# A change to a kernel

A Trainium2 kernel in raw Bass. Each change is traced through the code before it is run; then its result is given, and at the end why.

## The inputs

From the reference program:

~~~python
D_MODEL = 1024
BATCH = 1
SEQ = 256
DEPTH = 1
DEC_BATCH = 8
DEC_SEQ = 1
PAST_LEN = 2048
PAGE_SIZE = 128
N_HEADS = 16
QK_NOPE = 64
QK_ROPE = 32
QK_DIM = QK_NOPE + QK_ROPE
V_HEAD = 64
Q_LORA = 384
KV_LORA = 256
ROPE_THETA = 10000.0
CONV_CH = 1024
CONV_WIDTH = 31
CONV_BUF = CONV_WIDTH - 1
D_FF = 2816
N_BRANCH = 2
N_MOD = 9
Q_BLOCK = 128
EPS = 1e-6
IN_COLS = Q_LORA + KV_LORA + QK_ROPE + 2 * CONV_CH + N_BRANCH * D_MODEL
kernel_name = 'hybrid_mla_conformer_conv_macaron_step'
~~~

The reference program's inputs, by name, type and shape:

~~~text
x_prompt: float32 [1, 256, 1024]
x_sample: float32 [8, 1, 1024]
c_prompt: float32 [1, 1024]
c_sample: float32 [8, 1024]
cache_kv_latent: float32 [160, 128, 256]
cache_k_rope: float32 [160, 128, 32]
state_conv: float32 [8, 30, 1024]
page_table: int32 [8, 16]
w_ada: float32 [1024, 9216]
b_ada: float32 [9216]
g_norm_ffn1: float32 [1024]
w_ffn1_in: float32 [1024, 5632]
w_ffn1_out: float32 [2816, 1024]
g_norm_mix: float32 [1024]
w_in: float32 [1024, 4768]
g_q_lat: float32 [384]
w_uq: float32 [384, 16, 96]
g_q_head: float32 [96]
g_kv_lat: float32 [256]
w_uk: float32 [256, 16, 64]
w_uv: float32 [256, 16, 64]
g_k_head: float32 [96]
w_attn_out: float32 [16, 64, 1024]
w_dw: float32 [31, 1024]
b_dw: float32 [1024]
g_conv_norm: float32 [1024]
b_conv_norm: float32 [1024]
w_conv_out: float32 [1024, 1024]
w_out: float32 [1024, 1024]
g_norm_ffn2: float32 [1024]
w_ffn2_in: float32 [1024, 5632]
w_ffn2_out: float32 [2816, 1024]
~~~

## The kernel

This version passes the check below. Parts that the changes do not touch are left out, as marked.

~~~python
from contextlib import ExitStack
import numpy as np
import concourse.bass as bass
from concourse import mybir
F32 = mybir.dt.float32
F32R = mybir.dt.float32r
I32 = mybir.dt.int32
ALU = mybir.AluOpType
ACT = mybir.ActivationFunctionType
AX_X = mybir.AxisListType.X
ds = bass.ds
P = 128
# ... lines 13 to 15 left out
NB = 8
T = SEQ + NB
NT = 3
TILES = [(0, 128), (128, 128), (256, NB)]
H = 16
NOPE, ROPE, VH = 64, 32, 64
QK = NOPE + ROPE
QL, KL = 384, 256
LAT = QL + KL + ROPE
# ... lines 25 to 47 left out
def constants():
# ... lines 49 to 53 left out
    half = ROPE // 2
    inv = np.float32(10000.0) ** (-np.arange(half, dtype=np.float32) / np.float32(half))
    for t, pos in enumerate([np.arange(128), np.arange(128, 256), np.full(128, PAST)]):
# ... lines 57 to 63 left out
class Own:
    def __init__(self, eng, sem):
        self.eng, self.sem, self.n, self.i, self.step = eng, sem, 0, None, 0
    def done(self, ins):
        ins.then_inc(self.sem, 1)
        self.n += 1
    def value(self):
        return self.n if self.i is None else self.i * self.step + self.n
    def wait(self):
        self.eng.wait_ge(self.sem, self.value())
    def loop(self, i, step):
        self.i, self.step, self.at = i, step, self.n
# ... lines 76 to 78 left out
def decoder_layer(nc, x, out):
    ctx = ExitStack()
    with ctx:
# ... lines 82 to 84 left out
        def sb(name, shape, dt=F32, at=None):
            size = 4 * int(np.prod(shape[1:]))
            size = (size + 31) // 32 * 32
            if at is None:
                at = base[0]
                base[0] += size
            assert at + size <= 229344, (name, at, size)
            return nc.alloc_sbuf_tensor_at(name, shape, dt, offset=at)
# ... lines 93 to 112 left out
        table = sb("table", [1, PAGES], I32)
        ident = const[:, C_ID:C_ID + P]
        W = base[0]
        wukH = sb("wukH", [P, 2, D], F32R, at=W)
        wukL = sb("wukL", [P, 2, D], F32R, at=W + 8192)
        wukF = sb("wukF", [P, 2, D], at=W + 16384)
        wukT = sb("wukT", [P, H // 2, KL], at=W + 16384)
        wuvF = sb("wuvF", [P, 2, D], at=W + 16384)
        yH = sb("yH", [P, KT, T], F32R, at=W)
        yL = sb("yL", [P, KT, T], F32R, at=W + 8448)
        Z = W + 24576
        zbuf = sb("zbuf", [P, KT, CW - 1 + T], at=Z)
        stbuf = sb("stbuf", [P, KT, NB, CW - 1], at=Z + 9408)
        oH = sb("oH", [P, KT, T], F32R, at=Z)
        oL = sb("oL", [P, KT, T], F32R, at=Z + 8448)
        X = Z + 17088
        o = X
        crow = sb("crow", [NS, D], at=o); o += 4096
        vrow = sb("vrow", [P, P], at=o); o += 512
        dwrow = sb("dwrow", [CW, D], at=o); o += 4096
        xrow = sb("xrow", [P, 2, D], at=o); o += 8192
        xsrow = sb("xsrow", [NB, D], at=o); o += 4096
        strow = sb("strow", [120, 2, D], at=o); o += 8192
        grow = sb("grow", [1, B_N], at=o); o += 3328
        arow = sb("arow", [P, 2, 256], at=o); o += 2048
        o = X
        aH = sb("aH", [P, FT, T], F32R, at=o); o += FT * T * 4
        aL = sb("aL", [P, FT, T], F32R, at=o); o += FT * T * 4
        sg = sb("sg", [P, 2, T], at=o); o += 2112
        a32 = sb("a32", [P, 2, T], at=o); o += 2112
        o = X
        lat = sb("lat", [P, NT, LAT], at=o)
# ... lines 145 to 151 stand in the diff
        krT = sb("krT", [P, 2, P], at=o + 12544)
        nsum = sb("nsum", [P, 2, NPG, H], at=o + 13568)
        krq = sb("krq", [P, NPG, ROPE], at=o + 15616)
        ssr = sb("ssr", [P, 2, NPG], at=o + 17664)
        o += 18624
# ... lines 157 to 162 stand in the diff
        fin = sb("fin", [P, NT, D], at=o)
        o += 32768
        qtok = sb("qtok", [P, NT, H, QK], at=o)
        sS = sb("sS", [P, 2, 384], at=o + 8192)
        pS = sb("pS", [P, 2, 384], at=o + 11264)
        pTs = sb("pTs", [P, 2, 384], at=o + 14336)
        zst = sb("zst", [CW - 1 + NB, D], at=o)
        ctmp = sb("ctmp", [P, 2, T], at=o)
        sqb = sb("sqb", [P, 2, D], at=o)
        kTH = sb("kTH", [P, 2, KL], F32R, at=o + 8192)
        kTL = sb("kTL", [P, 2, KL], F32R, at=o + 10240)
        S = sb("S", [P, 2, NPG + 1, H], at=o + 12288)
        Pr = sb("Pr", [P, 2, NPG + 1, H], at=o + 14464)
        qabs = sb("qabs", [P, NB, 2, H], at=o + 17408)
        o += 18432
        vtok = sb("vtok", [P, 2, D], at=o)
        olrow = sb("olrow", [H, NB, KL], at=o)
        o += 8192
        qaH = sb("qaH", [P, NB, 2, H], F32R, at=o); o += 1024
        qaL = sb("qaL", [P, NB, 2, H], F32R, at=o); o += 1024
        qbd = sb("qbd", [P, NB, 4, H], at=o); o += 2048
        snew = sb("snew", [NB, NB, H], at=o); o += 512
        kvn = sb("kvn", [NB, KL], at=o); o += 1024
        kvTn = sb("kvTn", [P, 2, NB], at=o); o += 64
        krTn = sb("krTn", [ROPE, NB], at=o); o += 32
        qnT = sb("qnT", [P, H // 2, NB], at=o); o += 256
        qrT = sb("qrT", [P, H, NB], at=o); o += 512
        olat = sb("olat", [P, 2, H, NB], at=o); o += 1024
        krope = sb("krope", [P, NT, ROPE], at=o); o += 384
        ss6 = sb("ss6", [P, 6], at=o); o += 32
        ri6 = sb("ri6", [P, 6], at=o); o += 32
        hss = sb("hss", [P, 6, H], at=o); o += 384
        hrs = sb("hrs", [P, 6, H], at=o); o += 384
        gqk = sb("gqk", [P, 1], at=o); o += 32
        gqkb = sb("gqkb", [NB, QK], at=o); o += 384
        nm = sb("nm", [P, 2, 2], at=o); o += 32
        ls = sb("ls", [P, 2, 2], at=o); o += 32
        rl = sb("rl", [P, 2, 2], at=o); o += 32
        mx = sb("mx", [P, 2, H], at=o); o += 128
        gmx = sb("gmx", [P, 2, H], at=o); o += 128
        lsum = sb("lsum", [P, 2, H], at=o); o += 128
# ... lines 204 to 210 stand in the diff
        memz = sem("memz")
        vec_ps, gain_ps, x_ps, st_ps = map(sem, ["vec_ps", "gain_ps", "x_ps", "st_ps"])
        vec_sb, gain_sb, x_sb, st_sb = map(sem, ["vec_sb", "gain_sb", "x_sb", "st_sb"])
        wukh_done, wukl_done = sem("wukh_done"), sem("wukl_done")
        arow_done, at_ps = sem("arow_done"), sem("at_ps")
        cs_pad, cs_hi, cs_lo, qah_done = sem("cs_pad"), sem("cs_hi"), sem("cs_lo"), sem("qah_done")
        kT_ps, kTH_done, kTL_done, kn_ps, knsq_done, knsum_done = map(
            sem, ["kT_ps", "kTH_done", "kTL_done", "kn_ps", "knsq_done", "knsum_done"])
        norm_sum, norm_root = sem("norm_sum"), sem("norm_root")
        w_in = [sem(f"w_in{k}") for k in range(4)]
        w_hi, w_lo, w_used = sem("w_hi"), sem("w_lo"), sem("w_used")
        g_free = sem("g_free")
        sq_done, ssq_ps, root_done, un_done, uh_done, u_ready = map(
            sem, ["sq_done", "ssq_ps", "root_done", "un_done", "uh_done", "u_ready"])
        sg_done, prod_done, ah_done = sem("sg_done"), sem("prod_done"), sem("ah_done")
        lat_sq, lat_root, lat_ready = sem("lat_sq"), sem("lat_root"), sem("lat_ready")
# ... lines 227 to 233 stand in the diff
        def read(eng, n):
            eng.wait_ge(*((use_act, BY_ACT[n]) if n in BY_ACT else (use_dve, BY_DVE[n])))
        latH_done, latL_done, zst_done, z_free = sem("latH_done"), sem("latL_done"), sem("zst_done"), sem("z_free")
        new_sb = sem("new_sb")
        ss6_set, tok_ready, tok_sq, tok_ss, tok_root, tok_done = map(
            sem, ["ss6_set", "tok_ready", "tok_sq", "tok_ss", "tok_root", "tok_done"])
        rest_sb = sem("rest_sb")
        sc_ps, masked, nmax, exp_done, pn_done, pT_ps, pT_sb, pv_ps, o_sb = map(
            sem, ["sc_ps", "masked", "nmax", "exp_done", "pn_done", "pT_ps", "pT_sb", "pv_ps", "o_sb"])
        kv2_in = [sem(f"kv2_in{g}") for g in range(8)]
        sc2_ps, s_sb, mx_done, gmx_done, sub_done, p_done, lsum_done = map(
            sem, ["sc2_ps", "s_sb", "mx_done", "gmx_done",
                  "sub_done", "p_done", "lsum_done"])
        pg_rel, ol_done, os_ps, os_sb = map(sem, ["pg_rel", "ol_done", "os_ps", "os_sb"])
        y_done, mean_ps, yc_done, ysq_done, var_ps, ysd_done, yn_done, ysilu_done, yh_done, yl_done = map(
            sem, ["y_done", "mean_ps", "yc_done", "ysq_done", "var_ps", "ysd_done", "yn_done",
                  "ysilu_done", "yh_done", "yl_done"])
        oh_done, ol2_done = sem("oh_done"), sem("ol2_done")
        mrg_done, mh_done, ml_done = sem("mrg_done"), sem("mh_done"), sem("ml_done")
        fin_ps, fin_sb = sem("fin_ps"), sem("fin_sb")
        own_act, own_dve, own_pool = sem("own_act"), sem("own_dve"), sem("own_pool")
        written = sem("written")
        zst_out = sem("zst_out")
        n_written = [0]
        block = ctx.enter_context(nc.Block())
        def wview(w):
            return w.rearrange("(k p) n -> p k n", p=P)
        @block.sync
        def _(sp):
            def chunk(q, k, src, n_k, width, first=False):
                if not first:
                    sp.wait_ge(w_lo, 4 * q + k - 3)
# ... lines 266 to 270 left out
            sp.wait_ge(memz, 1)
# ... lines 272 to 334 left out
            sp.wait_ge(lat_ready, NT)
            for t, (t0, n) in enumerate(TILES):
# ... lines 337 to 358 left out
            sp.wait_ge(rest_sb, 5)
# ... lines 360 to 369 left out
                        pg = page(NPG * b + p)
                        sp.dma_start(kv2[:, NPG * s + p, :],
                                     x["cache_kv_latent"][ds(pg, 1), :, :].rearrange("o p n -> p (o n)")
                                     ).then_inc(kv2_in[4 * s + g], 16)
                        sp.dma_start(kr2[:, s, p, :],
                                     x["cache_k_rope"][ds(pg, 1), :, :].rearrange("o p n -> p (o n)")
                                     ).then_inc(kv2_in[4 * s + g], 16)
            sample_pages(0, 0, True)
            sample_pages(0, 1, True)
            with sp.Fori(1, 4) as i:
                sample_pages(i, 0, False)
                sample_pages(i, 1, False)
            with sp.Fori(1, 4) as i:
                gate_quad(i)
            pair_stage(Q_AO, wview(x["w_attn_out"].rearrange("h d n -> (h d) n")), 0, 4)
            pair_stage(Q_CO, wview(x["w_conv_out"]), 0, 4)
            pair_stage(Q_WO, wview(x["w_out"]), 0, 4)
            ffn_in(Q_FFN2_IN, x["w_ffn2_in"])
            ffn_out(Q_FFN2_OUT, x["w_ffn2_out"])
            for t, (t0, n) in enumerate(TILES):
                sp.wait_ge(fin_sb, t + 1)
                if t < 2:
                    put(out["y_prompt"][0, t0:t0 + n, :], fin[0:n, t, :])
                else:
                    put(out["y_sample"].rearrange("b o n -> (b o) n"), fin[0:n, t, :])
            sp.wait_ge(written, n_written[0])
            sp.wait_ge(zst_out, 32)
        @block.gpsimd
        def _(pool):
            nc.gpsimd.memset(vrow[:, :], 0.0).then_inc(memz, 1)
            nc.gpsimd.memset(ones[:, :], 1.0).then_inc(memz, 1)
            nc.gpsimd.memset(epsc[:, :], EPS).then_inc(memz, 1)
            nc.gpsimd.memset(arow[:, :, :], 0.0)
            nc.gpsimd.memset(zbuf[:, :, 0:CW - 1], 0.0).then_inc(memz, 1)
            pool.wait_ge(tok_done, 5)
            nc.gpsimd.memset(qbd[:, :, :, :], 0.0).then_inc(memz, 1)
            pool.wait_ge(pv_ps, H)
            nc.gpsimd.memset(S[:, :, NPG, :], NEG).then_inc(memz, 1)
            for b in range(NB):
                pool.wait_ge(mx_done, b + 1)
                nc.gpsimd.partition_all_reduce(gmx[:, b % 2, :], mx[:, b % 2, :], P, bass.bass_isa.ReduceOp.max
                                               ).then_inc(gmx_done, 1)
        @block.scalar
        def _(act):
            own = Own(act, own_act)
            f = nc.scalar.activation
            def ahead(q, k, width=SLOT):
                act.wait_ge(w_used, 4 * q + k + 1)
                hi(q + 1, k, width)
            def hi(q, k, width):
                act.wait_ge(w_in[k], 16 * q + 16)
                f(wH[:, k, 0:width], raw[:, k, 0:width], ACT.Copy).then_inc(w_hi, 1)
            act.sem_inc(arow_done, 2)
            act.wait_ge(memz, 4)
            act.wait_ge(vec_ps, 1)
            f(csil[:, :, 0:NS], PS[:, 0, 0:KT * NS].rearrange("p (a b) -> p a b", b=NS), ACT.Silu).then_inc(cs_hi, 1)
            f(vecT[:, :], PS[:, 0, 72:72 + V_N], ACT.Copy)
            f(wdw[:, :, :].rearrange("p a b -> p (a b)"), PS[:, 0, 200:200 + KT * CW], ACT.Copy).then_inc(vec_sb, 1)
            act.wait_ge(cs_hi, 1)
            act.wait_ge(cs_pad, 1)
            f(csH[:, :, :], csil[:, :, :], ACT.Copy).then_inc(cs_hi, 1)
            for k in range(4):
                hi(0, k, SLOT)
            with act.Fori(0, 18) as j:
                for m in range(2):
                    for k in range(2):
                        ahead(Q_ADA + j, 2 * m + k)
                    act.wait_ge(at_ps, 2 * j + m + 1)
                    f(arow[0:NS, m, :], PS[0:NS, 4 * m, 0:256], ACT.Copy).then_inc(arow_done, 1)
            act.wait_ge(in_wuk, 16)
            f(wukH[:, :, :], wukF[:, :, :], ACT.Copy).then_inc(wukh_done, 1)
            act.wait_ge(st_ps, 1)
            for i in range(2):
                for j in range(2):
                    f(stbuf[:, 4 * j:4 * j + 4, 4 * i:4 * i + 4, :].rearrange("p f b t -> p f (b t)"),
                      PS[:, 4 + 2 * i + j, 0:480].rearrange("p (f c) -> p f c", f=4), ACT.Copy).then_inc(st_sb, 1)
            def prenorm(n):
# ... lines 447 to 451 left out
                f(uH[:, :, SEQ:T], u[:, :, SEQ:T], ACT.Copy).then_inc(uh_done, 1)
# ... lines 453 to 457 left out
            def gated_group(q, f0, func, halves):
                def go(j, b):
# ... lines 460 to 464 left out
                    if halves:
                        for m in range(2):
                            act.wait_ge(prod_done, f0 + 2 * j + m + 3)
                            f(aH[:, ds(2 * j + m, 1), :].rearrange("p o n -> p (o n)"), a32[:, m, :], ACT.Copy
# ... lines 469 to 490 left out
            for t in (2, 0, 1):
                n = TILES[t][1]
                own.wait()
                f(junk[0:n, 0:QL], PS[0:n, 2 * t, 0:QL], ACT.Square, scale=QL ** -0.5,
                  accum_out=ss6[0:n, 2 * t:2 * t + 1])
                own.done(f(junk[0:n, 512:512 + KL], PS[0:n, 2 * t + 1, 0:KL], ACT.Square, scale=KL ** -0.5,
                           accum_out=ss6[0:n, 2 * t + 1:2 * t + 2]))
            own.wait()
# ... lines 499 to 503 left out
            filled(act, 0)
            for j in range(2):
                f(latH[:, 3 + j, :], PS[:, j, 0:T], ACT.Copy).then_inc(latH_done, 1)
            for j in range(2):
                f(zst[:, 512 * j:512 * j + 512], PS[0:CW - 1 + NB, 2 + j, :], ACT.Copy).then_inc(zst_done, 1)
            filled(act, 1)
            for j in range(3):
                f(latH[:, j, :], PS[:, 4 + j, 0:T], ACT.Copy).then_inc(latH_done, 1)
            for t in range(NT):
                n = TILES[t][1]
                b = 2 * t
                filled(act, 2 + t // 2)
                i_ = f(ktok[t][0:n, :, 0:NOPE], PS[0:n, b:b + 2, :].rearrange("p a (h d) -> p (a h) d", d=NOPE),
                       ACT.Copy)
                i_.then_inc(tok_ready, 1)
            def head_sq(i, tok, n):
                act.wait_ge(tok_sq, i + 1)
                f(junk[0:n, 0:H * QK], tok, ACT.Square).then_inc(tok_ss, 1)
            def head_root(i, n):
                act.wait_ge(tok_root, 2 * i + 1)
                f(hss[0:n, i, :], hss[0:n, i, :], ACT.Sqrt, bias=epsc[0:n, :], scale=1.0 / QK).then_inc(tok_root, 1)
            for t in range(NT):
                n = TILES[t][1]
                head_sq(t, ktok[t][0:n, :, :], n)
                head_root(t, n)
            filled(act, 4)
            f(wukT[:, :, :].rearrange("p a b -> p (a b)"), PS[:, 0:4, :].rearrange("p a b -> p (a b)"),
              ACT.Copy).then_inc(use_act, 1)
            for t in range(2):
                filled(act, 5 + t)
                b = 4 * ((5 + t) % 2)
                f(kT[:, :, 128 * t:128 * t + 128], PS[0:QK, b:b + 4, :].rearrange("p a (h n) -> p (a h) n", n=128),
                  ACT.Copy).then_inc(use_act, 1)
            act.wait_ge(zst_out, 32)
            for n in range(6):
                ahead(Q_UQV + n // 4, n % 4)
                b = 4 * ((7 + n) % 2)
                for t in range(NT):
                    m = TILES[t][1]
                    i_ = f(qtok[0:m, t, :, :].rearrange("p h d -> p (h d)")[:, 256 * n:256 * n + 256],
                           PS[0:m, b + t, 0:256], ACT.Copy)
                i_.then_inc(use_act, 1)
            for n in range(2):
                ahead(Q_UQV + 1, 2 + n)
# ... lines 548 to 571 stand in the diff
                    act.wait_ge(pv_ps, hd - 1)
                f(pTs[:, hd % 2, :], PS[:, 2 + hd % 2, 0:384], ACT.Copy).then_inc(pT_sb, 1)
            for hd in range(H):
                s = hd % 2
                act.wait_ge(nmax, hd + 1)
                if hd >= 2:
                    act.wait_ge(pT_ps, hd - 1)
                    act.wait_ge(pn_done, hd - 1)
                f(pS[:, s, 0:128], sS[:, s, 0:128], ACT.Exp, bias=nm[:, s, 0:1], accum_out=ls[:, s, 0:1])
                f(pS[:, s, 128:384], sS[:, s, 128:384], ACT.Exp, bias=nm[:, s, 1:2], accum_out=ls[:, s, 1:2]
                  ).then_inc(exp_done, 1)
                if hd >= 1:
                    turned(hd - 1)
            turned(H - 1)
            def page_hi(pg, n):
                act.wait_ge(kT_ps, pg + 1)
                act.wait_ge(sc2_ps, pg + 7)
                if n % 4 == 0:
                    f(krT[:, (n // 4) % 2, :], PS[:, 0, KL:KL + P], ACT.Copy)
                f(kTH[:, n % 2, :], PS[:, n % 2, 0:KL], ACT.Copy).then_inc(kTH_done, 1)
            def page_sq(pg, n):
                act.wait_ge(kn_ps, pg + 1)
                act.wait_ge(knsum_done, pg + 1)
                f(sqb[:, n % 2, :], PS[:, 2 + 2 * (n % 2):4 + 2 * (n % 2), :], ACT.Square).then_inc(knsq_done, 1)
            def norm_roots(b, s):
                act.wait_ge(norm_sum, b + 1)
                f(nsum[:, s, :, :], nsum[:, s, :, :], ACT.Sqrt, bias=epsc[:, :], scale=1.0 / QK).then_inc(norm_root, 1)
            def probabilities(b, s):
                act.wait_ge(sub_done, b + 1)
                act.wait_ge(pg_rel, 4 * b + 4)
                f(Pr[:, s, :, :], S[:, s, :, :], ACT.Exp).then_inc(p_done, 1)
            def sequence(b, s, first=False, last=False):
# ... lines 604 to 612 left out
            act.sem_inc(knsq_done, 2)
# ... lines 614 to 622 left out
            f(olat[:, :, :, :], PS[:, 0, 0:256].rearrange("p (k b h) -> p k h b", k=2, b=NB), ACT.Copy
              ).then_inc(os_sb, 1)
            act.wait_ge(os_ps, 1)
            f(oT[:, :, SEQ:T], PS[:, 1, 0:64].rearrange("p (f b) -> p f b", b=NB), ACT.Copy).then_inc(os_sb, 1)
            for kt in range(KT):
# ... lines 628 to 631 left out
                f(oH[:, kt, :], oT[:, kt, :], ACT.Copy).then_inc(oh_done, 1)
# ... lines 633 to 650 left out
            for kt in range(KT):
                act.wait_ge(ysilu_done, kt + 1)
                f(yH[:, kt, :], u[:, kt, :], ACT.Copy).then_inc(yh_done, 1)
# ... lines 654 to 656 left out
            with act.Fori(0, 2) as j:
                for m in range(2):
# ... lines 659 to 661 left out
                    f(uH[:, ds(4 * j + 2 * m, 2), :], mrg[:, ds(4 * j + 2 * m, 2), :], ACT.Copy).then_inc(mh_done, 1)
# ... lines 663 to 669 left out
            for t in range(NT):
                n = TILES[t][1]
                act.wait_ge(fin_ps, t + 1)
                f(fin[0:n, t, :].rearrange("p (a b) -> p a b", a=2), PS[0:n, 2 * t:2 * t + 2, :], ACT.Copy
                  ).then_inc(fin_sb, 1)
        @block.vector
        def _(dve):
# ... lines 677 to 684 left out
            dve.sem_inc(kTL_done, 2)
            dve.sem_inc(knsum_done, 2)
            dve.sem_inc(g_free, 2)
            dve.sem_inc(prod_done, 2)
# ... lines 689 to 711 left out
            for n, (part, g) in enumerate(((CF1, V_G1), (CM, V_GM), (CF2, V_G2))):
# ... lines 713 to 718 left out
            own.wait()
            def prenorm(n):
# ... lines 721 to 723 left out
                own.wait()
# ... lines 725 to 727 left out
                own.wait()
                own.done(v.tensor_tensor(us, us, amod[:, n, :, 1:NS], ALU.mult))
                own.wait()
# ... lines 731 to 764 left out
            def residual(m, b, gate, g):
# ... lines 766 to 773 left out
                own.wait()
# ... lines 775 to 784 left out
            dve.sem_inc(ah_done, 2)
# ... lines 786 to 795 left out
            own.wait()
            def rotate(dst, src, t, n, heads):
                half = ROPE // 2
# ... lines 799 to 804 left out
                own.done(v.tensor_tensor(b_[:, :, 0:half], src[:, :, half:ROPE], bc(sin[:, 0:half]), ALU.mult))
                own.done(v.tensor_tensor(b_[:, :, half:ROPE], src[:, :, 0:half], bc(sin[:, half:ROPE]), ALU.mult))
                own.wait()
                return v.tensor_tensor(dst, a, b_, ALU.add)
            for i, t in enumerate((2, 0, 1)):
# ... lines 810 to 818 left out
                rotate(krope[0:n, t:t + 1, :], PS[0:n, 2 * t + 1, KL:KL + ROPE].unsqueeze(1), t, n, 1
                       ).then_inc(lat_ready, 1)
            dve.wait_ge(lat_ready, NT)
            own.done(v.tensor_copy(kvn[:, :], lat[0:NB, 2, QL:QL + KL]))
            with dve.Fori(0, 2) as i:
                for n in range(2):
# ... lines 825 to 834 left out
                    dve.sem_inc(g_free, 1)
# ... lines 836 to 842 left out
            own.wait()
            dve.sem_inc(use_dve, 1)
# ... lines 845 to 848 left out
            own.done(v.tensor_copy(krTn[:, :], PS[0:ROPE, 7, 0:NB]))
            dve.wait_ge(latL_done, 5)
            own.wait()
            dve.sem_inc(use_dve, 1)
            own.done(v.tensor_tensor(gqk[:, :], vecT[:, V_GQH:V_GQH + 1], vecT[:, V_GKH:V_GKH + 1], ALU.mult))
            own.done(v.tensor_tensor(gqkb[:, :], gbc[0:NB, B_GQH:B_GQH + QK], gbc[0:NB, B_GKH:B_GKH + QK], ALU.mult))
            own.wait()
            own.done(v.tensor_scalar(gqkb[:, :], gqkb[:, :], SCALE, None, ALU.mult))
            v.tensor_scalar(gqk[:, :], gqk[:, :], SCALE, None, ALU.mult).then_inc(rest_sb, 1)
            def head_norm(i, tok3, n, scale_tok=True):
                dve.wait_ge(tok_ss, i + 1)
                v.tensor_reduce(hss[0:n, i, :], junk[0:n, 0:H * QK].rearrange("p (h d) -> p h d", h=H),
                                AX_X, ALU.add).then_inc(tok_root, 1)
                dve.wait_ge(tok_root, 2 * i + 2)
                own.done(v.reciprocal(hrs[0:n, i, :], hss[0:n, i, :]))
                own.wait()
                if scale_tok:
                    return v.tensor_tensor(tok3, tok3, hrs[0:n, i, :].unsqueeze(2).to_broadcast([n, H, QK]), ALU.mult)
            for t in range(NT):
                n = TILES[t][1]
                dve.wait_ge(tok_ready, t + 1)
                own.done(v.tensor_copy(ktok[t][0:n, :, NOPE:QK], krope[0:n, t, :].unsqueeze(1).to_broadcast([n, H, ROPE])))
                own.wait()
                if t >= 1:
                    dve.sem_inc(use_dve, 1)
                dve.sem_inc(tok_sq, 1)
                i_ = head_norm(t, ktok[t][0:n, :, :], n, t < 2)
                if t < 2:
                    i_.then_inc(tok_done, 1)
            for n_ in range(6):
                ahead(Q_UQV + n_ // 4, n_ % 4)
            for n_ in range(2):
# ... lines 881 to 893 stand in the diff
                    own.done(i_)
                    own.wait()
                    own.done(v.tensor_tensor(qtok[0:n, t, :, :], qtok[0:n, t, :, :],
                                             gqkb[:, :].unsqueeze(1).to_broadcast([n, H, QK]), ALU.mult))
                    own.wait()
                    own.done(v.tensor_copy(qnrow[:, :, :], qtok[0:n, t, :, 0:NOPE]))
                    for r in range(4):
# ... lines 901 to 928 stand in the diff
                if hd >= 2:
                    dve.wait_ge(exp_done, hd - 1)
                v.tensor_tensor(sS[:, s, :], PS[:, s, 0:384], const[:, C_MASK:C_MASK + 384], ALU.add
                                ).then_inc(masked, 1)
                dve.wait_ge(masked, hd + 1)
                v.tensor_reduce(nm[:, s, 0:1], sS[:, s, 0:128], AX_X, ALU.max, negate=True)
                v.tensor_reduce(nm[:, s, 1:2], sS[:, s, 128:384], AX_X, ALU.max, negate=True).then_inc(nmax, 1)
            mask_max(0)
            for hd in range(H):
                s = hd % 2
                if hd + 1 < H:
                    mask_max(hd + 1)
                dve.wait_ge(exp_done, hd + 1)
                own.done(v.reciprocal(rl[:, s, :], ls[:, s, :]))
                own.wait()
                v.tensor_scalar(pS[:, s, 0:128], pS[:, s, 0:128], rl[:, s, 0:1], None, ALU.mult)
                v.tensor_scalar(pS[:, s, 128:384], pS[:, s, 128:384], rl[:, s, 1:2], None, ALU.mult
                                ).then_inc(pn_done, 1)
                if hd >= 2 and hd % 2 == 0:
                    dve.wait_ge(pv_ps, hd)
                    v.tensor_copy(oT[:, hd // 2 - 1, 0:SEQ], PS[:, 4 + (hd // 2 - 1) % 2, 0:SEQ]).then_inc(o_sb, 1)
            dve.wait_ge(pv_ps, H)
            v.tensor_copy(oT[:, H // 2 - 1, 0:SEQ], PS[:, 4 + (H // 2 - 1) % 2, 0:SEQ]).then_inc(o_sb, 1)
            def page_lo(pg, n):
                dve.wait_ge(kTH_done, pg + 1)
                v.tensor_tensor(kTL[:, n % 2, :], PS[:, n % 2, 0:KL], kTH[:, n % 2, :].bitcast(F32), ALU.subtract
                                ).then_inc(kTL_done, 1)
            def page_sum(pg, n, s):
                dve.wait_ge(knsq_done, pg + 3)
                v.tensor_reduce(nsum[:, s, n, :], sqb[:, n % 2, :].rearrange("p (h d) -> p h d", h=H),
                                AX_X, ALU.add).then_inc(knsum_done, 1)
            def raw_scores(b, s):
# ... lines 961 to 964 left out
            def rope_squares(b, s):
                kr = kr2[:, s, :, :]
                own.wait()
                own.done(v.tensor_tensor(krq[:, :, :], kr, kr, ALU.mult))
                own.wait()
                own.done(v.tensor_reduce(ssr[:, s, :], krq[:, :, :], AX_X, ALU.add))
            def norm_sums(b, s):
                own.wait()
# ... lines 973 to 976 left out
            def scores(b, s):
                dve.wait_ge(norm_root, b + 1)
                ns = nsum[:, s, :, :]
                own.done(v.reciprocal(ns, ns))
                own.done(v.tensor_copy(S[0:NB, s, NPG, :], snew[:, ds(b, 1), :].rearrange("p o h -> p (o h)")))
                own.wait()
                dve.wait_ge(s_sb, b + 2)
                own.done(v.tensor_tensor(S[:, s, 0:NPG, :], S[:, s, 0:NPG, :], ns, ALU.mult))
                own.wait()
                v.tensor_reduce(mx[:, s, :], S[:, s, :, :].rearrange("p j h -> p h j"), AX_X, ALU.max
                                ).then_inc(mx_done, 1)
# ... lines 988 to 996 left out
            def latent_out(b):
                dve.wait_ge(pg_rel, 4 * b + 12)
                own.wait()
                own.done(v.reciprocal(rden[:, :], PS[0:H, 7, KL:KL + 1]))
                own.wait()
                v.tensor_scalar(olrow[:, ds(b, 1), :].rearrange("p o n -> p (o n)"), PS[0:H, 7, 0:KL], rden[:, :], None,
                                ALU.mult).then_inc(ol_done, 1)
            def tap(f_, t):
# ... lines 1005 to 1007 left out
                own.wait()
# ... lines 1009 to 1012 left out
            def sequence(b, s, first=False, last=False):
                for n in range(NPG):
# ... lines 1015 to 1021 left out
                    if not first:
                        if n == 0:
                            norm_sums(b - 1, 1 - s)
                        if n == 1:
                            scores(b - 1, 1 - s)
# ... lines 1027 to 1036 left out
            dve.sem_inc(s_sb, 1)
            dve.sem_inc(p_done, 2)
            dve.sem_inc(ol_done, 1)
            dve.wait_ge(memz, 6)
# ... lines 1041 to 1050 left out
            scores(7, 1)
# ... lines 1052 to 1058 left out
            own.wait()
            own.done(v.tensor_reduce(ys, dtmp[:, :, :, :], AX_X, ALU.add))
            zn = dtmp[:, 0, :, 0:KT].rearrange("p b f -> p f b")
            own.wait()
            own.done(v.tensor_tensor(zn, zbuf[:, :, CW - 1 + SEQ:CW - 1 + T],
                                     wdw[:, :, CW - 1:CW].to_broadcast([P, KT, NB]), ALU.mult))
            own.wait()
            own.done(v.tensor_tensor(ys, ys, zn, ALU.add))
            own.wait()
# ... lines 1068 to 1070 left out
            dve.sem_inc(z_free, 1)
# ... lines 1072 to 1084 left out
            own.wait()
# ... lines 1086 to 1103 left out
            with dve.Fori(0, 2) as j:
                own.loop(j, 2)
                for m in range(2):
# ... lines 1107 to 1113 left out
                    own.wait()
# ... lines 1115 to 1131 left out
        def _(pe):
# ... lines 1133 to 1138 left out
            def pair(q, ks, kts, banks, mov, nk):
                for i, (dq, k) in enumerate(ks):
                    pe.wait_ge(w_lo, 4 * (q + dq) + k + 1)
                    k0, k1 = kts[i]
                    for m in range(2):
                        for kt in range(k0, k1):
                            c = slice((kt - k0) * 256 + 128 * m, (kt - k0) * 256 + 128 * m + 128)
# ... lines 1146 to 1148 left out
            pe.wait_ge(memz, 4)
# ... lines 1150 to 1156 left out
            pe.sem_inc(at_ps, 2)
            pe.wait_ge(vec_sb, 1)
            pe.wait_ge(cs_lo, 1)
            def mod_rows(j, m):
                pe.wait_ge(arow_done, 2 * j + m + 1)
                for i in range(2):
                    k = 2 * m + i
                    pe.wait_ge(w_lo, 4 * (Q_ADA + j) + k + 1)
                    for kt in range(4):
                        c = slice(256 * kt, 256 * kt + 256)
# ... lines 1167 to 1189 left out
            for kt in range(KT):
                if kt >= 4:
                    pe.wait_ge(x_sb, kt - 3)
                c = slice(P * kt, P * kt + P)
# ... lines 1194 to 1239 left out
            for kt in range(KT):
                q, k = Q_QKV + kt // 4, kt % 4
                pe.wait_ge(w_lo, 4 * q + k + 1)
                for t, (t0, n) in enumerate(TILES):
# ... lines 1244 to 1252 left out
            pe.wait_ge(lat_ready, NT)
# ... lines 1254 to 1257 left out
            for j in range(2):
                for t, (t0, n) in enumerate(TILES):
# ... lines 1260 to 1264 left out
            for j in range(3):
                for t, (t0, n) in enumerate(TILES):
                    tr(PS[:, 4 + j, t0:t0 + n], lat[0:n, t, 128 * j:128 * j + 128], ident[0:n, 0:n])
            tr(PS[0:ROPE, 7, 0:NB], krope[0:NB, 2, :], ident[0:NB, 0:NB]).then_inc(use_ps, 1)
            for t, (t0, n) in enumerate(TILES):
                if t == 0:
                    pe.wait_ge(wukl_done, 1)
                    pe.wait_ge(latL_done, 2)
                    read(pe, 0)
                if t == 2:
                    read(pe, 1)
# ... lines 1276 to 1283 left out
            read(pe, 2)
            for j in range(H // 2):
                for kt in range(2):
                    at = KL * j + 128 * kt
                    i_ = tr(PS[:, at // 512, at % 512:at % 512 + 128], wukF[:, kt, 128 * j:128 * j + 128], ident)
            i_.then_inc(use_ps, 1)
            def by_head(use, tok):
                b = 4 * (use % 2)
                for hd in range(H):
                    i_ = tr(PS[0:QK, b + hd // 4, 128 * (hd % 4):128 * (hd % 4) + 128], tok[:, hd, :], ident)
                i_.then_inc(use_ps, 1)
            for t in range(2):
                read(pe, 3 + t)
                pe.wait_ge(tok_done, t + 1)
                by_head(5 + t, ktok[t])
            pe.wait_ge(latL_done, 5)
            for n_ in range(6):
                q, k = Q_UQV + n_ // 4, n_ % 4
                read(pe, 5 + n_)
                pe.wait_ge(w_lo, 4 * q + k + 1)
                b = 4 * ((7 + n_) % 2)
                for t, (t0, n) in enumerate(TILES):
                    for kt in range(3):
                        i_ = product(PS[0:n, b + t, 0:256], (latH[:, kt, t0:t0 + n], latL[:, kt, t0:t0 + n]),
                                     (wH[:, k, 256 * kt:256 * kt + 256], wL[:, k, 256 * kt:256 * kt + 256]),
                                     kt == 0, kt == 2)
                i_.then_inc(w_used, 1)
            read(pe, 11)
            for n_ in range(2):
                pe.wait_ge(w_lo, 4 * (Q_UQV + 1) + 2 + n_ + 1)
                for t in range(2):
                    for kt in range(2):
                        c = slice(512 * kt, 512 * kt + 512)
                        i_ = product(PS[:, 4 + 2 * n_ + t, :],
# ... lines 1318 to 1336 stand in the diff
                for hd in range(H):
                    a = slice(64 * (hd % 2), 64 * (hd % 2) + 64)
                    at = 64 * kt + NB * (hd // 2)
# ... lines 1340 to 1351 stand in the diff
                    pe.wait_ge(masked, hd - 1)
                mm(PS[:, b, 0:128], qT[:, hd, 0:128], kT[:, hd, 0:128], start=True, stop=True)
                mm(PS[:, b, 128:384], qT[:, hd, 128:256], kT[:, hd, :], start=True, stop=True).then_inc(sc_ps, 1)
            def turn_probs(hd):
                b = 2 + hd % 2
                pe.wait_ge(pn_done, hd + 1)
                if hd >= 2:
                    pe.wait_ge(pT_sb, hd - 1)
                for j in range(3):
                    c = slice(128 * j, 128 * j + 128)
                    i_ = tr(PS[:, b, c], pS[:, hd % 2, c], ident)
                i_.then_inc(pT_ps, 1)
            def values(hd):
                b = 4 + (hd // 2) % 2
                a = slice(64 * (hd % 2), 64 * (hd % 2) + 64)
                vc = slice(VH * hd, VH * hd + VH)
                pe.wait_ge(pT_sb, hd + 1)
                if hd % 2 == 0 and hd >= 4:
                    pe.wait_ge(o_sb, hd // 2 - 1)
                mm(PS[a, b, 0:SEQ], vtok[:, 0, vc], pTs[:, hd % 2, 0:SEQ], start=True, stop=False)
                mm(PS[a, b, 128:SEQ], vtok[:, 1, vc], pTs[:, hd % 2, SEQ:384], start=False, stop=True
                   ).then_inc(pv_ps, 1)
# ... lines 1374 to 1382 stand in the diff
            values(H - 1)
            def turn(use, s, n, pg):
                if n % 4 == 0:
                    pe.wait_ge(kv2_in[4 * s + n // 4], 128 * use + 128)
                pe.wait_ge(kTL_done, pg + 1)
                if n % 4 == 0:
                    tr(PS[:, 0, KL:KL + P], kr2[:, s, n:n + 4, :].rearrange("p a b -> p (a b)"), ident)
                tr(PS[:, n % 2, 0:128], kv2[:, NPG * s + n, 0:128], ident)
                tr(PS[:, n % 2, 128:256], kv2[:, NPG * s + n, 128:256], ident).then_inc(kT_ps, 1)
            def keys(b, n, pg):
                s = n % 2
                pe.wait_ge(kTL_done, pg + 3)
                pe.wait_ge(knsq_done, pg + 1)
                for c in range(2):
                    for kt in range(2):
                        a = slice(128 * kt, 128 * kt + 128)
                        w = slice(512 * c, 512 * c + 512)
                        i_ = product(PS[:, 2 + 2 * s + c, :], (kTH[:, s, a], kTL[:, s, a]),
                                     (wukH[:, kt, w], wukL[:, kt, w]), kt == 0, kt == 1)
                i_.then_inc(kn_ps, 1)
                if n == 0:
                    pe.wait_ge(s_sb, b + 1)
                if n % 4 == 0:
                    mm(PS[:, 6, H * n:H * n + 4 * H], krT[:, (n // 4) % 2, :],
                       qbd[:, ds(b, 1), :, :].rearrange("p o j h -> p (o j h)"), start=True, stop=False)
                for kt in range(2):
                    a = slice(128 * kt, 128 * kt + 128)
                    i_ = product(PS[:, 6, H * n:H * n + H], (kTH[:, s, a], kTL[:, s, a]),
                                 (qaH[:, ds(b, 1), kt, :].rearrange("p o h -> p (o h)"),
                                  qaL[:, ds(b, 1), kt, :].rearrange("p o h -> p (o h)")),
                                 False, kt == 1 and n % 4 == 3)
                i_.then_inc(sc2_ps, 1)
# ... lines 1415 to 1452 left out
            for hd in range(H):
                a = slice(64 * (hd % 2), 64 * (hd % 2) + 64)
# ... lines 1455 to 1480 left out
            for t, (t0, n) in enumerate(TILES):
# ... lines 1482 to 1488 left out
OUTPUTS = [("y_prompt", (1, SEQ, D)), ("y_sample", (NB, 1, D)), ("kv_latent_prompt", (1, SEQ, KL)),
           ("k_rope_prompt", (1, SEQ, ROPE)), ("conv_state_prompt", (1, CW - 1, D)),
           ("kv_latent_sample", (NB, 1, KL)), ("k_rope_sample", (NB, 1, ROPE)),
# ... lines 1492 to 1504 left out
~~~

## The check

Each version is built for the chip and then run in the instruction-level simulator with its race detector on. The run must end, and the outputs must be finite and agree with the reference within bounds. A version can fail by a data race, a semaphore race, a deadlock, NaN or inf, wrong values, a read of memory that it has not written, or a refusal by the build. The simulator fills memory that was never written with NaN and refuses most reads of bytes that still belong to an earlier tile.

## Change 1, to the kernel above

~~~diff
--- before.py
+++ after.py
@@ -145,7 +145,7 @@
         latH = sb("latH", [P, LT, T], F32R, at=o + 8064)
         latL = sb("latL", [P, LT, T], F32R, at=o + 8064 + 5280)
         ropet = sb("ropet", [P, 2, H, ROPE], at=o + 8064)
-        qnrow = sb("qnrow", [NB, H, NOPE], at=o + 8064)
+        qnrow = sb("qnrow", [NB, H, NOPE], at=o + 12160)
         oT = sb("oT", [P, KT, T], at=o)
         mrg = sb("mrg", [P, KT, T], at=o + 8448)
         kr2 = sb("kr2", [P, 2, NPG, ROPE], at=o + 8448)
@@ -157,6 +157,7 @@
         qT = sb("qT", [QK, H, SEQ], at=o)
         kT = sb("kT", [QK, H, SEQ], at=o + 16384)
         ktok = [sb(f"ktok{t}", [P, H, QK], at=a) for t, a in enumerate([o, o + 6144, o + 16384])]
+        qr4 = sb("qr4", [NB, H, 4, ROPE], at=o)
         kv2 = sb("kv2", [P, 2 * NPG, KL], at=o)
         sig = sb("sig", [P, 2 * KT, T], at=o)
         dtmp = sb("dtmp", [P, KT, NB, CW - 1], at=o)
@@ -204,7 +205,6 @@
         rden = sb("rden", [H, 1], at=o); o += 32
         tmp8 = sb("tmp8", [P, 2, NB], at=o); o += 64
         junk = u[:, :, :].rearrange("p a b -> p (a b)")
-        qr4 = junk[0:NB, 0:2048].rearrange("p (h r d) -> p h r d", h=H, r=4)
         PS = ctx.enter_context(nc.psum_tensor("PS", [P, 8, 512], F32))
         in_vec, in_gain, in_wuk, in_x, in_st, in_wuv = map(
             sem, ["in_vec", "in_gain", "in_wuk", "in_x", "in_st", "in_wuv"])
@@ -227,7 +227,7 @@
         use_ps = sem("use_ps")
         use_act, use_dve = sem("use_act"), sem("use_dve")
         FILLED = {n: i + 1 for i, n in enumerate([0, 1, 2, 3, 4, 5, 6, 14, 15, 16, 17, 18])}
-        BY_ACT = {n: i + 1 for i, n in enumerate([4, 5, 6, 7, 8, 9, 10, 11, 12, 13, 14, 15, 17])}
+        BY_ACT = {n: i + 1 for i, n in enumerate([4, 5, 6, 7, 8, 9, 10, 11, 12, 13, 15, 17, 18])}
         BY_DVE = {n: i + 1 for i, n in enumerate([0, 1, 2, 3])}
         def filled(eng, n):
             eng.wait_ge(use_ps, FILLED[n])
@@ -548,24 +548,25 @@
             for t in range(2):
                 i_ = f(vtok[:, t, :].rearrange("p (c n) -> p c n", c=2), PS[:, 4 + t:8:2, :], ACT.Copy)
             i_.then_inc(use_act, 1)
-            for t in range(NT):
+            for i, t in enumerate((2, 0, 1)):
                 n = TILES[t][1]
-                head_sq(NT + t, qtok[0:n, t, :, :].rearrange("p h d -> p (h d)"), n)
-                head_root(NT + t, n)
+                if t == 1:
+                    filled(act, 15)
+                    for m in range(2):
+                        i_ = f(qabs[:, :, :, m:H:2],
+                               PS[:, 4 + m, 0:128].rearrange("p (k h b) -> p b k h", k=2, h=H // 2), ACT.Copy)
+                    i_.then_inc(use_act, 1)
+                    act.wait_ge(use_act, BY_ACT[15])
+                    f(qaH[:, :, :, :], qabs[:, :, :, :], ACT.Copy).then_inc(qah_done, 1)
+                head_sq(NT + i, qtok[0:n, t, :, :].rearrange("p h d -> p (h d)"), n)
+                head_root(NT + i, n)
             for t in range(2):
-                filled(act, 14 + t)
+                filled(act, 17 + t)
                 if t == 0:
                     act.wait_ge(rest_sb, 1)
-                b = 4 * ((14 + t) % 2)
+                b = 4 * ((17 + t) % 2)
                 f(qT[:, :, 128 * t:128 * t + 128], PS[0:QK, b:b + 4, :].rearrange("p a (h n) -> p (a h) n", n=128),
                   ACT.Copy, scale=gqk[0:QK, :]).then_inc(use_act, 1)
-            filled(act, 17)
-            for m in range(2):
-                i_ = f(qabs[:, :, :, m:H:2], PS[:, 4 + m, 0:128].rearrange("p (k h b) -> p b k h", k=2, h=H // 2),
-                       ACT.Copy)
-            i_.then_inc(use_act, 1)
-            act.wait_ge(use_act, BY_ACT[17])
-            f(qaH[:, :, :, :], qabs[:, :, :, :], ACT.Copy).then_inc(qah_done, 1)
             def turned(hd):
                 act.wait_ge(pT_ps, hd + 1)
                 if hd >= 2:
@@ -881,13 +882,25 @@
                 ahead(Q_UQV + 1, 2 + n_)
             for n_ in range(7, 14):
                 read(dve, n_)
-            for t in range(NT):
+            def samples_q():
+                filled(dve, 14)
+                own.done(v.tensor_copy(qnT[:, :, :], PS[:, 0, 0:64].rearrange("p (a b) -> p a b", b=NB)))
+                own.done(v.tensor_copy(qrT[:, :, :], PS[:, 0, 64:192].rearrange("p (a b) -> p a b", b=NB)))
+                own.wait()
+                dve.sem_inc(rest_sb, 1)
+                dve.wait_ge(memz, 5)
+                for j in range(4):
+                    a = slice(32 * j, 32 * j + 32)
+                    own.done(v.tensor_copy(qbd[a, :, j, :].rearrange("p b h -> p h b"), qrT[a, :, :]))
+                own.wait()
+                dve.sem_inc(rest_sb, 1)
+            for i, t in enumerate((2, 0, 1)):
                 n = TILES[t][1]
                 part = qtok[0:n, t, :, NOPE:QK]
                 own.done(rotate(part, part, t, n, H))
                 own.wait()
                 dve.sem_inc(tok_sq, 1)
-                i_ = head_norm(NT + t, qtok[0:n, t, :, :], n)
+                i_ = head_norm(NT + i, qtok[0:n, t, :, :], n)
                 if t < 2:
                     i_.then_inc(tok_done, 1)
                 else:
@@ -901,28 +914,19 @@
                         own.done(v.tensor_copy(qr4[:, :, r, :], qtok[0:n, t, :, NOPE:QK]))
                     own.wait()
                     dve.sem_inc(tok_done, 1)
-            filled(dve, 16)
-            own.done(v.tensor_copy(qnT[:, :, :], PS[:, 0, 0:64].rearrange("p (a b) -> p a b", b=NB)))
-            own.done(v.tensor_copy(qrT[:, :, :], PS[:, 0, 64:192].rearrange("p (a b) -> p a b", b=NB)))
-            own.wait()
-            dve.sem_inc(rest_sb, 1)
-            dve.wait_ge(memz, 5)
-            for j in range(4):
-                a = slice(32 * j, 32 * j + 32)
-                own.done(v.tensor_copy(qbd[a, :, j, :].rearrange("p b h -> p h b"), qrT[a, :, :]))
-            own.wait()
-            dve.sem_inc(rest_sb, 1)
+                if t == 0:
+                    samples_q()
             dve.wait_ge(qah_done, 1)
             v.tensor_tensor(qaL[:, :, :, :], qabs[:, :, :, :], qaH[:, :, :, :].bitcast(F32), ALU.subtract
                             ).then_inc(rest_sb, 1)
-            filled(dve, 18)
+            filled(dve, 16)
             own.done(v.tensor_tensor(snew[:, :, :], PS[0:NB, 0, 0:128].rearrange("p (b h) -> p b h", b=NB),
                                      hrs[0:NB, 2, :].unsqueeze(1).to_broadcast([NB, NB, H]), ALU.mult))
             own.wait()
+            dve.sem_inc(rest_sb, 1)
             own.done(v.tensor_tensor(snew[:, :, :], snew[:, :, :],
                                      const[0:NB, C_NEW:C_NEW + 128].rearrange("p (b h) -> p b h", b=NB), ALU.add))
             own.wait()
-            dve.sem_inc(rest_sb, 1)
             def mask_max(hd):
                 s = hd % 2
                 dve.wait_ge(sc_ps, hd + 1)
@@ -1318,19 +1322,15 @@
                                      (latH[:, 3 + kt, 128 * t:128 * t + 128], latL[:, 3 + kt, 128 * t:128 * t + 128]),
                                      (wH[:, 2 + n_, c], wL[:, 2 + n_, c]), kt == 0, kt == 1)
                 i_.then_inc(w_used, 1)
-            for t in range(2):
-                read(pe, 12 + t)
-                pe.wait_ge(tok_done, 3 + t)
-                by_head(14 + t, qtok[:, t, :, :])
-            read(pe, 14)
-            pe.wait_ge(tok_done, 5)
+            read(pe, 12)
+            pe.wait_ge(tok_done, 3)
             for j in range(H // 2):
                 tr(PS[:, 0, NB * j:NB * j + NB], qnrow[:, 2 * j:2 * j + 2, :].rearrange("p a d -> p (a d)"), ident[0:NB, 0:NB])
             for hd in range(H):
                 i_ = tr(PS[:, 0, 64 + NB * hd:64 + NB * hd + NB],
                         qr4[:, hd, :, :].rearrange("p r d -> p (r d)"), ident[0:NB, 0:NB])
             i_.then_inc(use_ps, 1)
-            read(pe, 15)
+            read(pe, 13)
             pe.wait_ge(rest_sb, 2)
             read(pe, 4)
             for kt in range(2):
@@ -1340,12 +1340,17 @@
                     i_ = mm(PS[:, 4 + hd % 2, at:at + NB], wukT[a, hd // 2, 128 * kt:128 * kt + 128], qnT[a, hd // 2, :],
                             start=True, stop=True)
             i_.then_inc(use_ps, 1)
-            read(pe, 17)
+            read(pe, 15)
             for kt in range(2):
                 mm(PS[0:NB, 0, 0:128], kvTn[:, kt, :], qabs[:, :, kt, :], start=(kt == 0), stop=False)
             mm(PS[0:NB, 0, 0:128], krTn[:, :], qrT[0:ROPE, :, :].rearrange("p h b -> p b h"), start=False, stop=True
                ).then_inc(use_ps, 1)
-            pe.wait_ge(rest_sb, 5)
+            for t in range(2):
+                if t == 1:
+                    pe.wait_ge(rest_sb, 5)
+                pe.wait_ge(tok_done, 4 + t)
+                by_head(17 + t, qtok[:, t, :, :])
+            read(pe, 18)
             def scores(hd):
                 b = hd % 2
                 if hd >= 2:
@@ -1374,9 +1379,10 @@
             pe.sem_inc(sc2_ps, 8)
             pe.sem_inc(pg_rel, 8)
             scores(0)
+            scores(1)
             for hd in range(H):
-                if hd + 1 < H:
-                    scores(hd + 1)
+                if hd + 2 < H:
+                    scores(hd + 2)
                 turn_probs(hd)
                 if hd >= 1:
                     values(hd - 1)
~~~

### Trace

1. The hunks in order.
 - Hunk 1 moves `qnrow` from `o + 8064` to `o + 12160` (SBUF).
 - Hunk 2 adds `qr4` as its own SBUF tensor at the base of `qT`/`ktok0`/`kv2`. Hunk 3 drops the old `qr4` view of `junk`.
 - Hunk 4 renumbers `BY_ACT` (semaphore `use_act`): 14 goes out and 18 comes in.
 - Hunk 5 (ACT) changes the tile order to (2, 0, 1), moves the `qabs`/`qaH` copies in front of tile 1's squares, and makes the two `qT` copies uses 17 and 18.
 - Hunk 6 (DVE) adds `samples_q` and the new tile order, indexing `hss`/`hrs` by `NT + i`.
 - Hunk 7 (DVE) calls `samples_q` at `t == 0`, filters on use 16 for `snew`, and moves one `rest_sb` increment.
 - Hunks 8 and 9 (PE) put the sample transposes first (uses 14 to 16) and the head transposes last (17, 18).
 - Hunk 10 (PE) issues `scores` two heads ahead.

2. `qnrow` at its new place: does it hit `ropet`? `ropet` takes 2·16·32·4 = 4096 bytes, 8064 to 12160. `qnrow` takes 16·64·4 = 4096 bytes, 12160 to 16256. They are disjoint. It does cover the end of `latH` (8064 to 13344) and part of `latL` (13344 to 18624). Their last readers are the PE products of uses 7 to 13. Before the writes, DVE runs `for n_ in range(7, 14): read(dve, n_)`, whose last wait is `use_act` at 10. ACT raises that after copying use 13's result out of PSUM. Closed by that line.

3. `qr4` at its new place: 16·4·32·4 = 8192 bytes, so it covers all of `ktok0` (6144 bytes) and the start of `ktok1`. Who may still read those? PE's `by_head(5 + t, ktok[t])`, for uses 5 and 6. ACT copies `kT` from them under `filled(act, 5 + t)`, and `use_act` at 10 comes later on ACT. The DVE copies into `qr4` stand behind the same `read(dve, 13)`. The later overwrite by `qT` waits for `filled(act, 17)`, which PE raises after its transposes of `qr4`. Closed.

4. The use counts. `FILLED` gives 14→8, 15→9, 16→10, 17→11, 18→12, and PE now raises `use_ps` in exactly that order. `BY_ACT` gives 13→10, 15→11, 17→12, 18→13. ACT's increments after use 13 come in the order `qabs`, `qT` t=0, `qT` t=1: 11, 12, 13. The tables agree with the code. `read(pe, 13)`, `read(pe, 15)` and `read(pe, 18)` all resolve through `BY_ACT`.

5. Banks. Use 14 and use 16 take bank 0, use 15 takes banks 4 and 5, use 17 starts at 4·(17 % 2) = 4, and use 18 starts at 0. Use 17 overwrites banks 4 and 5 after `read(pe, 15)`. Use 18 overwrites bank 0, last read by DVE for `snew`, after `pe.wait_ge(rest_sb, 5)`. The moved `rest_sb` increment follows `own.wait()` on that read, so the read is complete. Uses are ordered.

6. `tok_done` under the new order, counted by hand. The keys give 1 and 2 (`if t < 2: i_.then_inc(tok_done, 1)`). In the query loop, t=2 with i=0 gives 3 through `dve.sem_inc(tok_done, 1)`. Tile t=0 with i=1 gives 4. Tile t=1 with i=2 gives 5. PE waits for 3 before use 14, then for 4 and 5. These agree with the DVE order.

7. `rest_sb`: `gqk` gives 1, `samples_q` gives 2 and 3, `qaL` gives 4, `snew` gives 5. PE's wait for 2 before use 15 needs only the first increment in `samples_q`, which stands before `dve.wait_ge(memz, 5)`. So use 15 can start.

8. That `memz` wait has moved from after the whole tile loop to inside it. Who raises `memz` to 5? The GpSimd block is printed whole: `vrow`, `ones`, `epsc` and `zbuf` give 1 to 4. Then comes `pool.wait_ge(tok_done, 5)`, followed by the `qbd` memset, which gives 5. No hunk alters those lines.

9. Question: is `tok_done` 5 reachable before DVE needs `memz` 5? DVE executes the loop as t=2 (3), t=0 (4), then `if t == 0: samples_q()`. Inside it:
 - `filled(dve, 14)` passes, because PE had `tok_done` 3.
 - The copies to `qnT` and `qrT` run and `rest_sb` becomes 2.
 - `dve.wait_ge(memz, 5)` sees 4.
 The fifth `tok_done` increment is attached to `head_norm` of t=1, the next iteration on this same DVE stream, and it cannot issue past the wait. The pool sees 4 < 5 and does not memset `qbd`. Each waits for the other.

10. Could an unseen increment break the cycle? A hidden credit on `tok_done` would already have disturbed PE's `pe.wait_ge(tok_done, t + 1)` for the keys, where the count must start at zero for the ordering to hold. The before version reaches 5 with the five printed increments, and there DVE asked for `memz` 5 only after all five. The printed lines leave no other source for either semaphore.

11. The other engines at the stall. PE issues uses 15 and 16 if their inputs arrive. Use 15 needs `rest_sb` 2, which holds. ACT passes `filled(act, 15)`, writes `qabs` and `qaH`, then blocks in `head_sq(5, ...)` on `tok_sq` 6, which DVE would raise for t=1. PE does use 16, then `by_head(17, ...)` with `tok_done` 4, and stops at `rest_sb` 5. SP stops at `sp.wait_ge(rest_sb, 5)`. No engine can free the pair. The Trainium skill's hang page names an unsatisfiable set of semaphore waits as a usual cause of a hang at kernel level.

12. `scores` two ahead, briefly: for hd=2, called in trip 0, PE waits for `masked` 1. DVE raises that from `mask_max(0)`, which needs only `sc_ps` 1. PE's `turn_probs(0)` follows. No new cycle shows there, and the run never gets that far.

13. Weighing. The moved SBUF tensors, the use tables and the banks close on printed lines. The cycle between DVE's wait for `memz` 5 and the pool's wait for `tok_done` 5 depends on no timing: it is met on every schedule, in the second trip of the query loop. The accesses before it show no race. The forecast is that the run stops there and does not end.

Verdict before the run: it deadlocks (chance of passing: 2 in 100).

### Result

The version deadlocked.

~~~text
DeadlockException: Deadlock detected!
simulate(): machine quiescent with 23 timeline(s) still parked — deadlock:
  core 0 I-2288: parked on SemWait { wait: SyncWait { sync_type: semaphore, id: 164, ant_name: Some("tok_done"), wait_mode: sem_ge_imm, wait_value: Some(5), wait_reg: None }, receive_overhead_ns: 35 }
  core 0 I-2876: parked on SemWait { wait: SyncWait { sync_type: semaphore, id: 161, ant_name: Some("tok_sq"), wait_mode: sem_ge_imm, wait_value: Some(6), wait_reg: None }, receive_overhead_ns: 8 }
  core 0 I-4788: parked on SemWait { wait: SyncWait { sync_type: semaphore, id: 106, ant_name: Some("memz"), wait_mode: sem_ge_imm, wait_value: Some(5), wait_reg: None }, receive_overhead_ns: 7 }
[cut]
~~~

## Trying a fix

Step 9 found this fault: the parked `tok_done` 5 is the pool's wait, `memz` 5 is DVE's in `samples_q`, and `tok_sq` 6 is ACT's `head_sq(5, ...)` of step 11. The pool's threshold must fall to a count DVE has already given, 3.

~~~diff
--- before.py
+++ after.py
@@ -402,5 +402,5 @@
             nc.gpsimd.memset(arow[:, :, :], 0.0)
             nc.gpsimd.memset(zbuf[:, :, 0:CW - 1], 0.0).then_inc(memz, 1)
-            pool.wait_ge(tok_done, 5)
+            pool.wait_ge(tok_done, 3)
             nc.gpsimd.memset(qbd[:, :, :, :], 0.0).then_inc(memz, 1)
             pool.wait_ge(pv_ps, H)
~~~

The sample tile raises `tok_done` to 3 before `samples_q`, so the pool can clear `qbd` and give `memz` 5. By the printed offsets `qbd` shares no bytes with tiles 0 and 1 of `qtok`, and DVE writes it only after that wait, so the earlier memset should not race. Increments 4 and 5 follow the counted three on DVE. The remaining risk lies behind the deadlock: the reused SBUF bytes, the earlier `rest_sb` 5 on SP, and its left-out lines. Chance of passing: 87 in 100.

The patched version passed the check.

The run confirms that the cycle is gone and that nothing behind it failed the check; the patched version was not run on a chip. The patch cures the fault and gives up no part of the change. The cause's "must fall to a count DVE has already given, 3" is too narrow: DVE has given 4 by then, so a threshold of 4 would do too. By the printed offsets the wait that stays guards no shared bytes.

## Why change 1 failed

In the passing kernel the `memz` wait followed the whole tile loop, after all five increments; that order protected these lines. On the printed offsets `qbd` begins at X + 80064, past the FFN buffers' end at X + 50688, and DVE still waits for the memset before it writes `qbd`.

The rule comes from the code: a wait must not precede, on its own engine, the increment its release needs. It depends on no timing, so a chip would hang too (not run).

The trace in hindsight. The forecast was right. Step 9 decided it, with step 8 supplying the pool's order and step 6 the count of four. Step 10 rested on left-out lines: its argument that a hidden `tok_done` credit would have disturbed the key waits is a guess about unseen code, and the deadlock now settles that no such credit saved the run. The result also bears out step 11's stop of ACT. The trace named no second fault, and the patched version differs in the pool's threshold alone, so steps 2 to 5 and 12 are consistent with its pass.

To carry over. When a block containing a semaphore wait is moved earlier on its engine, find what the raising engine itself waits for, directly or through other engines, and check that none of those increments now stands behind the moved wait.
